# A change to a kernel

A Trainium2 kernel in Tile for eight cores. Each change is traced through the code before it is run; then its result is given, and at the end why.

## The inputs

From the reference program:

~~~python
D_MODEL = 2048
BATCH = 1
SEQ = 256
DEPTH = 1
D_MIX = D_MODEL
D_ATTN = D_MIX // 2
D_SSM = D_MIX - D_ATTN
HEAD_DIM = 128
N_HEADS = D_ATTN // HEAD_DIM
N_KV = 2
HEADS_PER_KV = N_HEADS // N_KV
D_KV = N_KV * HEAD_DIM
CMP_LEN = 32
CMP_STRIDE = 16
CMP_HIDDEN = HEAD_DIM
SEL_BLOCK = 64
N_SELECT = 16
WINDOW = 512
WIN_Q_BLOCK = 128
SEL_Q_BLOCK = 32
N_BUCKETS = 32
MAX_DISTANCE = 128
SSM_GROUP = 16
SSM_GROUPS = D_SSM // SSM_GROUP
SSM_STATE = 64
D_FF = 5632
EPS = 1e-6
N_IN = D_ATTN + 6 * D_KV + 3 * N_HEADS + D_SSM
NEG = -1e30
kernel_name = "hymba_nsa_s5_macaron_block"
~~~

The reference program's inputs, by name, type and shape, before any split over the cores:

~~~text
x: bfloat16 [1, 256, 2048]
ffn1_norm: bfloat16 [1, 2048]
ffn1_w1: bfloat16 [1, 2048, 5632]
ffn1_w3: bfloat16 [1, 2048, 5632]
ffn1_w2: bfloat16 [1, 5632, 2048]
mix_norm: bfloat16 [1, 2048]
w_in: bfloat16 [1, 2048, 3608]
cmp_pe_k: bfloat16 [1, 32, 128]
cmp_w1_k: bfloat16 [1, 4096, 128]
cmp_b1_k: bfloat16 [1, 128]
cmp_w2_k: bfloat16 [1, 128, 128]
cmp_pe_v: bfloat16 [1, 32, 128]
cmp_w1_v: bfloat16 [1, 4096, 128]
cmp_b1_v: bfloat16 [1, 128]
cmp_w2_v: bfloat16 [1, 128, 128]
rel_bias: bfloat16 [32, 8]
ssm_lam_re: bfloat16 [1, 64, 64]
ssm_lam_im: bfloat16 [1, 64, 64]
ssm_log_step: bfloat16 [1, 64]
ssm_b_re: bfloat16 [1, 64, 64, 16]
ssm_b_im: bfloat16 [1, 64, 64, 16]
ssm_c_re: bfloat16 [1, 64, 16, 64]
ssm_c_im: bfloat16 [1, 64, 16, 64]
ssm_d: bfloat16 [1, 1024]
glu_w: bfloat16 [1, 1024, 1024]
glu_b: bfloat16 [1, 1024]
w_out: bfloat16 [1, 2048, 2048]
ffn2_norm: bfloat16 [1, 2048]
ffn2_w1: bfloat16 [1, 2048, 5632]
ffn2_w3: bfloat16 [1, 2048, 5632]
ffn2_w2: bfloat16 [1, 5632, 2048]
final_norm: bfloat16 [2048]
~~~

## The kernel

This version passes the check below. Parts that the changes do not touch are left out, as marked.

~~~python
import math
LOG = []
import ml_dtypes
import numpy as np
import concourse.bass as bass
from concourse import mybir
BF = mybir.dt.bfloat16
HF = mybir.dt.float16
F32 = mybir.dt.float32
ACT = mybir.ActivationFunctionType
ALU = mybir.AluOpType
AX = mybir.AxisListType
MESH = ("core_a", "core_b", "hbm")
NH = 2
T = 256 // NH
EPS = 1e-6
PS = 2.0 ** -6
NEG = -1e30
MAGIC = 12582912.0
GC = math.sqrt(2.0 / math.pi)
L = 8
DEPTH = 2
C = 32
Cn = C // NH
ORDER = ("D1B D2A finA D2B fssA fs2A *6 aA finB *20 nA n2A bA fssB fs2B e1A e5A e2A e6A bB aB sA c5A nB "
         "n2B s2A s3A peA c6A e2B e6B e1B e5B dA yA e3A gA g4A c5B gtB c6B y2A y4A kA gtA dB e3B *4 "
         "g2A qA k2A e4A gB g4B qB hA tA e4B t2A t3A sB h2A h4A kB *33 h3A s2B s3B pA p2A g2B tB "
         "oA k2B zA z2A z3A t2B t3B yB hB *6 wA pB y2B y4B w2A p2B w3A h2B h4B *23 w4A w5A *4 h3B "
         "zB oB TA *6 U0A wB z2B z3B NA N2A w2B w3B U1A E0A X0A w4B w5B U2A U1B NB N2B E1A X1A U0B "
         "E2A X2A U2B U3A E2B X2B U4A E3A X3A U5B E1B X1B F1A E4A X4A U5A F2A E5A X5A U4B U3B E0B X0B F3A "
         "F1B E5B X5B E4B X4B E3B X3B RA OA TB F2B F3B RB OB ")
def input_shard_spec():
    col3 = (None, None, MESH)
    return {
        "ffn1_w1": col3, "ffn1_w3": col3, "ffn1_w2": col3,
        "ffn2_w1": col3, "ffn2_w3": col3, "ffn2_w2": col3,
        "mix_norm": (None, MESH), "ffn2_norm": (None, MESH), "final_norm": (MESH,),
        "rel_bias": (None, MESH),
        "ssm_lam_re": (None, MESH, None), "ssm_lam_im": (None, MESH, None),
        "ssm_log_step": (None, MESH),
        "ssm_b_re": (None, MESH, None, None), "ssm_b_im": (None, MESH, None, None),
        "ssm_c_re": (None, MESH, None, None), "ssm_c_im": (None, MESH, None, None),
        "ssm_d": (None, MESH), "glu_w": col3, "glu_b": (None, MESH), "w_out": col3,
    }
def _buckets():
    d = np.arange(256)
    nf = np.maximum(d, 1).astype(np.float32)
    large = 16 + (np.log(nf / np.float32(16)) / np.float32(math.log(8.0)) * np.float32(16)).astype(np.int32)
    large = np.minimum(large, 31)
    return np.where(d < 16, d, large)
def _consts():
    idn = np.eye(128, dtype=np.float32)
    cst = np.zeros((128, 297), np.float32)
    cst[:, 0:128] = np.eye(128)[::-1]
    s = np.arange(128)
    cst[:, 128:256] = ((s[:, None] // 64) == ((s[None, :] % 32) // 16))
    cst[:, 256:265] = np.arange(9)[None]
    cst[:, 265:297] = 8.0 * np.arange(32)[None]
    oh = np.zeros((33, 512), np.float32)
    bk = _buckets()
    for k in range(512):
        dist = 255 - k
        oh[bk[dist] if dist >= 0 else 32, k] = 1.0
    b = ml_dtypes.bfloat16
    return idn.astype(b), cst.astype(b), oh.astype(b)
def kernel(tc, ins, outs):
    nc = tc.nc
    V, S, G, PE, Q = nc.vector, nc.scalar, nc.gpsimd, nc.tensor, nc.sync
    out = outs[0]
    id_np, cst_np, oh_np = _consts()
    id_d = nc.inline_tensor(id_np, "id_tab")
    cst_d = nc.inline_tensor(cst_np, "cst_tab")
    oh_d = nc.inline_tensor(oh_np, "oh_tab")
    pid = Q.partition_id()
    pG = pid // 4
    pj = pid % 4
    vG = V.partition_id() // 4
    P = tc.tile_pool
    with P(name="w", bufs=1) as wp, P(name="a", bufs=1) as ap, P(name="tmp", bufs=1) as tp, \
            P(name="psA", bufs=4, space=bass.MemoryType.PSUM) as psA, \
            P(name="psB", bufs=3, space=bass.MemoryType.PSUM) as psB, \
            P(name="psW", bufs=1, space=bass.MemoryType.PSUM) as psW, \
            P(name="dr", bufs=1, space=bass.MemoryType.DRAM) as dp:
        def pa(shape, dt=F32, tag="A"):
            pool = psA if tag == "A" else psB
            return pool.tile(shape, dt, tag=tag, name="ps" + tag)
        hr = range(NH)
        rs = [ap.tile([128, 8, 256], HF, name=f"rs{h}") for h in hr]
        hg = [ap.tile([128, 8, 256], HF, name=f"hg{h}") for h in hr]
        ss1 = [ap.tile([128, 8, 1], F32, name=f"ss1_{h}") for h in hr]
        ss2 = [ap.tile([128, 8, 1], F32, name=f"ss2_{h}") for h in hr]
        ss3 = [ap.tile([128, 8, 1], F32, name=f"ss3_{h}") for h in hr]
        nbs = [(0, 7), (7, 8)]
        cpall = [ap.tile([128, 8, 2 * nbs[h][1]], F32, name=f"cpall{h}") for h in hr]
        hall = [[ap.tile([128, 8, 2 * T], HF, name=f"hall{h}_{g}") for g in range(3)] for h in hr]
        def part(h, g, n, dt=None):
            v = hall[h][g][:].rearrange("p r t -> p (r t)")[:, n * 8 * T:(n + 1) * 8 * T]
            if dt is not None:
                v = v.bitcast(dt)
            return v.rearrange("p (r t) -> p r t", r=8)
        def piece(h, i, split=False):
            if split and i // 2 == 1:
                return part(h, 1, i % 2)
            return hall[h][i // 2][:, :, (i % 2) * T:(i % 2) * T + T]
        kvall = [part(h, 1, 0) for h in hr]
        aall = [part(h, 1, 1) for h in hr]
        yall = [part(h, 2, 0, BF) for h in hr]
        sall = [part(h, 2, 1, BF) for h in hr]
        shared = []
        for grp in (hg, hall[0], hall[1], ss1, ss2, ss3, cpall):
            shared += [t[:] for t in grp]
        with tc.collective(replica_groups=[list(range(8))], shared_outs=shared, sems=18 * NH) as cc, \
                tc.manual_schedule():
            semi = [0]
            def send(dst, src, **kw):
                s = cc.sems[semi[0]]
                semi[0] += 1
                inc = cc.remote_dma_broadcast_einops(dst, src, remote_sem=s, **kw)
                cc.wait_inc(s, inc, acquire=[dst])
            def bcast(dst, src):
                f = " ".join("abc"[:len(src.shape) - 1])
                send(dst, src, repeat=f"R p {f} -> S p R {f}")
            def a2a(dst, src):
                send(dst, src, rearrange="R p S f -> S p R f")
            dmas = []
            def ld(o, i, depth=0):
                d = Q.dma_start(out=o, in_=i)
                if depth < 0:
                    return
                if depth:
                    tc.add_manual_dep(d.ins, dmas[-depth].ins.name,
                                      mybir.DependencyInfo(mybir.DependencyClass.Sync, mybir.DependencyReason.DATA),
                                      reason="load queue depth")
                dmas.append(d)
            idb = ap.tile([128, 128], BF, name="idb")
            idf = ap.tile([128, 128], F32, name="idf")
            idh = ap.tile([128, 128], HF, name="idh")
            onesf = ap.tile([128, 128], F32, name="onesf")
            onesb = ap.tile([128, 1], BF, name="onesb")
            mhalf = ap.tile([128, 2], F32, name="mhalf")
            cst = ap.tile([128, 297], BF, name="cst")
            jb = cst[:, 0:128]
            xoT = ap.tile([128, 2, 256], F32, name="xoT")
            h1 = ap.tile([128, 2, 256], F32, name="h1")
            R1 = ap.tile([128, 256], F32, name="R1")
            hid1 = ap.tile([128, NH, 6, T], HF, name="hid1")
            wu = wp.tile([128, 16, 128], BF, name="wu")
            wkv = wp.tile([128, 16, 128], BF, name="wkv")
            wc = wp.tile([128, 16, 67], BF, name="wc")
            wq = wp.tile([128, 16, 128], BF, name="wq")
            ep_ctx = P(name="early", bufs=1)
            ep = ep_ctx.__enter__()
            xr = ep.tile([128, 2, 2048], BF, name="xr")
            g1r = ep.tile([16, 128], BF, name="g1r")
            b1b = ap.tile([128, 2], BF, name="b1b")
            cw2 = ap.tile([128, 2, 128], BF, name="cw2")
            gm = ap.tile([128, 2, 2], BF, name="gm")
            gfb = ap.tile([128, 256], BF, name="gfb")
            lam = ep.tile([128, 2, 4], BF, name="lam")
            lsb = ep.tile([128, 4], BF, name="lsb")
            bcz = ep.tile([128, 2, 4, 2, 16], BF, name="bcz")
            cl = ep.tile([128, 2, 2, 64], BF, name="cl")
            dcol = ap.tile([128, 2], BF, name="dcol")
            rb = ap.tile([33, 1], BF, name="rb")
            ohb = ep.tile([33, 512], BF, name="ohb")
            xo = ep.tile([128, 2, 256], BF, name="xo")
# ... lines 167 to 170 left out
            peT = ap.tile([64, 2, 32], BF, name="peT")
# ... lines 172 to 174 left out
            def w13_tiles(sfx):
                return (wp.tile([128, 16, 768], BF, name="w13a" + sfx, tag="w13a"),
                        wp.tile([128, 16, 640], BF, name="w13b" + sfx, tag="w13b"))
            def w13_loads(w, n1, n3):
                v1 = ins[n1][0].rearrange("(j p) c -> p j c", p=128)
                v3 = ins[n3][0].rearrange("(j p) c -> p j c", p=128)
                res = [[], []]
                for kc in range(4):
                    ks = slice(kc * 4, kc * 4 + 4)
                    res[0].append([(w[0][:, ks, 0:384], v1[:, ks, 0:384]), (w[0][:, ks, 384:768], v3[:, ks, 0:384])])
                    res[1].append([(w[1][:, ks, 0:320], v1[:, ks, 384:704]), (w[1][:, ks, 384:640], v3[:, ks, 384:640])])
                res[1][0].insert(0, (w[1][:, :, 320:384], v3[:, :, 640:704]))
                return res
            def wsl(w, k, i, b):
                if i < 3:
                    return w[0][:, k, b * 384 + i * 128:b * 384 + i * 128 + 128]
                if i < 5:
                    return w[1][:, k, b * 384 + (i - 3) * 128:b * 384 + (i - 3) * 128 + 128]
                return w[1][:, k, 256:384]
            def w2_tiles(sfx):
                return [wp.tile([128, 8, 256], BF, name=f"w2_{i}{sfx}", tag=f"w2_{i}") for i in range(6)]
            def w2_load(w2, nm, depth):
                v = ins[nm][0].rearrange("(r q) c -> q r c", q=704)
                for i in range(6):
                    n = 128 if i < 5 else 64
                    ld(w2[i][0:n, :, :], v[i * 128:i * 128 + n, :, :], depth)
            w13 = w13_tiles("x")
            l1 = w13_loads(w13, "ffn1_w1", "ffn1_w3")
            w2 = w2_tiles("x")
            def small(o, i):
                G.dma_start(out=o, in_=i)
            for a, nm in enumerate(("re", "im")):
                small(lam[:, a, :], ins["ssm_lam_" + nm][0].rearrange("(m two) p -> (two p) m", two=2))
            for two in range(2):
                sl = slice(64 * two, 64 * two + 64)
                small(lsb[sl, :], ins["ssm_log_step"][0].rearrange("(m two) -> two m", two=2)[two, :].partition_broadcast(64))
            for two in range(2):
                sl = slice(64 * two, 64 * two + 64)
                for a, nm in enumerate(("re", "im")):
                    small(bcz[sl, a, :, two, :], ins["ssm_b_" + nm][0].rearrange("(m two) p h -> two p m h", two=2)[two])
            small(rb[0:32, :], ins["rel_bias"][:, :])
            small(ohb[:], oh_d[:, :])
            small(dcol[:, 0:1], ins["ssm_d"].rearrange("o f -> f o"))
            small(dcol[:, 1:2], ins["glu_b"].rearrange("o f -> f o"))
            for a, nm in enumerate(("mix_norm", "ffn2_norm")):
                small(gm[:, a, :], ins[nm][0].rearrange("(m p) -> p m", p=128))
            for a, nm in enumerate(("k", "v")):
                small(b1b[:, a:a + 1], ins["cmp_b1_" + nm].rearrange("o f -> f o"))
            ld(idb[:], id_d[:, :])
            ld(g1r[:], ins["ffn1_norm"][0].rearrange("(j p) -> j p", p=128))
            ld(xr[:, :, 0:512], xv[:, :, 0:512])
            ld(xr[:, :, 512:1024], xv[:, :, 512:1024])
            ld(cst[:], cst_d[:, :])
            for kc in range(4):
                for o, i in l1[0][kc]:
                    ld(o, i, 4)
                if kc < 2:
                    ld(xr[:, :, (kc + 2) * 512:(kc + 3) * 512], xv[:, :, (kc + 2) * 512:(kc + 3) * 512], 3)
                if kc == 1:
                    for a, nm in enumerate(("re", "im")):
                        clv = ins["ssm_c_" + nm][0].rearrange("g h p -> (g h) p")
                        ld(cl[:, a, :, :], clv.unsqueeze(1).broadcast_to([128, 2, 64]), -1)
            for kc in range(4):
                for o, i in l1[1][kc]:
                    ld(o, i, 4)
            ld(xo[:], xv[:, :, bass.ds(pid * 256, 256)], -1)
            for a, nm in enumerate(("k", "v")):
                ld(cw2[:, a, :], ins["cmp_w2_" + nm][0], -1)
            for a, nm in enumerate(("k", "v")):
                ld(peT[32 * a:32 * a + 32, a, :],
                   ins["cmp_pe_" + nm][0].rearrange("l d -> d l")[bass.ds(pj * 32, 32), :], -1)
            ld(gfb[:], ins["final_norm"][:].partition_broadcast(128), -1)
            w2_load(w2, "ffn1_w2", 2)
            win = ins["w_in"][0].rearrange("(j p) c -> p j c", p=128)
            for q_ in range(2):
                ks = slice(8 * q_, 8 * q_ + 8)
                ld(wu[:, ks, :], win[:, ks, bass.ds(2584 + pid * 128, 128)], DEPTH)
            ld(wc[:, :, 0:32], win[:, :, bass.ds(1024 + pG * 128 + pj * 32, 32)], DEPTH)
            ld(wc[:, :, 32:64], win[:, :, bass.ds(1280 + pG * 128 + pj * 32, 32)], DEPTH)
            ld(wc[:, :, 64:67], win[:, :, bass.ds(2560 + pid * 3, 3)], DEPTH)
            def rstd_from(ssq, n):
                ms = tp.tile([128, n], F32, name="ms", tag="ms", bufs=2)
                V.tensor_scalar(ms[:], ssq, PS * PS / 2048.0, PS * PS * EPS, ALU.mult, ALU.add)
                r = tp.tile([128, n], F32, name="rs", tag="rs", bufs=2)
                G.tensor_tensor(r[:], ms[:], mhalf[:, 0:n], op=ALU.pow)
                return r
            def bcast_rows(r, n, R, c0):
                ps = pa([128, n * 128], F32)
                for i in range(n):
                    dg = tp.tile([128, 128], F32, name="dg", tag="dg", bufs=2)
                    V.tensor_scalar(dg[:], idf[:], r[:, i:i + 1], None, ALU.mult)
                    PE.matmul(ps[:, i * 128:(i + 1) * 128], onesf[:], dg[:], start=True, stop=True)
                S.copy(R[:, c0:c0 + n * 128], ps[:])
            def hid_a(psg, psu, Rg, Ru, n, w):
                g_ = tp.tile([128, 256], F32, name="g_", tag="g_", bufs=2)
                V.tensor_tensor(g_[0:n, 0:w], psg, Rg, op=ALU.mult)
                th = tp.tile([128, 256], F32, name="th", tag="th", bufs=2)
                S.activation(th[0:n, 0:w], g_[0:n, 0:w], ACT.Tanh, scale=0.5)
                u_ = tp.tile([128, 256], F32, name="u_", tag="u_", bufs=2)
                V.scalar_tensor_tensor(u_[0:n, 0:w], psu, PS, Ru, ALU.mult, ALU.mult)
                return g_, th, u_
            def hid_b(gu, dst, n, w):
                g_, th, u_ = gu
                V.scalar_tensor_tensor(g_[0:n, 0:w], th[0:n, 0:w], 1.0, g_[0:n, 0:w], ALU.add, ALU.mult)
                gv, uv = g_[0:n, 0:w], u_[0:n, 0:w]
                if w == 256:
                    gv, uv = gv.rearrange("p (h t) -> p h t", h=NH), uv.rearrange("p (h t) -> p h t", h=NH)
                V.tensor_tensor(dst, gv, uv, op=ALU.mult)
            def hid_evict(psg, psu, Rg, Ru, dst, n, w):
                hid_b(hid_a(psg, psu, Rg, Ru, n, w), dst, n, w)
            V.tensor_copy(idf[:], idb[:])
            V.tensor_copy(idh[:], idb[:])
            g1ps = pa([128, 16], BF)
            PE.transpose(g1ps[:], g1r[:], idb[0:16, 0:16])
            g1 = ap.tile([128, 16], F32, name="g1")
            V.tensor_scalar(g1[:], g1ps[:], PS, None, ALU.mult)
            xT = ep.tile([128, 16, 256], HF, name="xT")
            def xtrans(c):
                for kq in (2 * c, 2 * c + 1):
                    ps = pa([128, 2, 256], BF)
                    for k in range(2):
                        for tt in range(2):
                            PE.transpose(ps[:, k, tt * 128:tt * 128 + 128], xr[:, tt, (kq * 2 + k) * 128:(kq * 2 + k + 1) * 128], idb[:])
                    if kq % 2 == 0 or c >= 2:
                        V.tensor_tensor(xT[:, kq * 2:kq * 2 + 2, :], ps[:],
                                        g1[:, kq * 2:kq * 2 + 2].unsqueeze(2).broadcast_to([128, 2, 256]), op=ALU.mult)
                    else:
                        for k in range(2):
                            S.activation(xT[:, kq * 2 + k, :], ps[:, k, :], ACT.Copy, scale=g1[:, kq * 2 + k:kq * 2 + k + 1])
            sq0 = tp.tile([128, 2], F32, name="sq0")
            R0 = R1
            def xstats():
                for tt in range(2):
                    junk = ep.tile([128, 2048], BF, name="junk", tag="jk")
                    S.activation(junk[:], xr[:, tt, :], ACT.Square, accum_out=sq0[:, tt:tt + 1])
                return rstd_from(sq0[:], 2)
            def up1(accs, tiles, ks, korder=True):
                def mm(k, a_, i):
                    for b in range(2 if i < 5 else 1):
                        PE.matmul(a_[:, b * 256:(b + 1) * 256], wsl(w13, k, i, b), xT[:, k, :],
                                  start=(k == 0 and b == 0), stop=(k == 15 and (b == 1 or i == 5)))
                if korder:
                    for k in ks:
                        for a_, i in zip(accs, tiles):
                            mm(k, a_, i)
                else:
                    for a_, i in zip(accs, tiles):
                        for k in ks:
                            mm(k, a_, i)
            def hid1_evict(a_, i):
                if i < 5:
                    hid_evict(a_[:, 0:256], a_[:, 256:512], R0[:], R0[:], hid1[:, :, i, :], 128, 256)
                else:
                    hid_evict(a_[0:64, 0:256], a_[64:128, 0:256], R0[0:64, :], R0[64:128, :], hid1[0:64, :, 5, :], 64, 256)
            dcf = ap.tile([128, 2], F32, name="dcf")
            H = ap.tile([128, 384], BF, name="H")
            cmask = ap.tile([128, 15], F32, name="cmask")
            A = ap.tile([128, 2, 9, 4], F32, name="Apow")
            Gn = ap.tile([128, 2, 9, 128], BF, name="Gn")
            ET = ap.tile([128, 2, 8, 128], BF, name="ET")
            Kd = ap.tile([128, 8, 128], BF, name="Kd")
            cosR = ap.tile([128, NH, 4, Cn], F32, name="cosR")
            sO = ap.tile([128, 2, NH, 4, Cn], F32, name="sO")
            rho = ap.tile([128, 2, 4, Cn], F32, name="rho")
            gmf = ap.tile([128, 2, 2], F32, name="gmf")
            D_ = {}
            def cpow_g():
                cpow, Cm = D_["g"]
                for q0 in (0, 3, 6):
                    cpow(G, Gn, q0, q0 + 3, Cm, 3, "b", True)
                    yield
            def prep():
                def t4(name, n=4):
                    return ep.tile([128, n], F32, name=name)
                lamf = ep.tile([128, 2, 4], F32, name="lamf")
                V.tensor_copy(lamf[:], lam[:])
                lre, lim = lamf[:, 0, :], lamf[:, 1, :]
                st = t4("st")
                S.activation(st[:], lsb[:], ACT.Exp)
                zz, thn = t4("zz"), t4("thn")
                V.tensor_tensor(zz[:], lre, st[:], op=ALU.mult)
                V.scalar_tensor_tensor(thn[:], lim, 1.0 / (2.0 * math.pi), st[:], ALU.mult, ALU.mult)
                magn = ep.tile([128, 9, 4], F32, name="magn")
                V.tensor_tensor(magn[:], zz[:].unsqueeze(1).broadcast_to([128, 9, 4]), cst[:, 256:265].unsqueeze(2).broadcast_to([128, 9, 4]), op=ALU.mult)
# ... lines 359 to 362 left out
                vv = ep.tile([128, 41, 4], F32, name="vv")
                V.tensor_tensor(vv[:], thn[:].unsqueeze(1).broadcast_to([128, 41, 4]), mult, op=ALU.mult)
                trig = ep.tile([128, 3, 41, 4], F32, name="trig")
                rnd = ep.tile([128, 41, 4], F32, name="rnd")
                for a, (sc, of) in enumerate(((1.0, 0.0), (1.0, 0.25), (0.5, 0.0))):
                    va = ep.tile([128, 41, 4], F32, name="va", tag="va", bufs=2)
# ... lines 369 to 397 left out
                Bb = ep.tile([128, 2, 4, 32], F32, name="Bb")
                bt = ep.tile([128, 4, 32], F32, name="bt")
# ... lines 400 to 405 left out
                Bbb = ep.tile([128, 2, 128], BF, name="Bbb")
                V.tensor_copy(Bbb[:], Bb[:].rearrange("p a m x -> p a (m x)"))
                yield
                Cm = ep.tile([128, 2, 4, 32], F32, name="Cm")
# ... lines 410 to 413 left out
                Cn2 = ep.tile([128, 4, 32], F32, name="Cn2")
                V.tensor_scalar(Cn2[:], Cm[:, 1], -1.0, None, ALU.mult)
                En = ep.tile([128, 2, 8, 128], BF, name="En", tag="jk")
                def cpow(E, dst, n0, n, X, nch, tg, conj=False):
                    for q0 in range(n0, n, nch):
# ... lines 419 to 424 left out
                        t1 = ep.tile(shp, F32, name="t1", tag="cp1" + tg)
                        t2 = ep.tile(shp, F32, name="t2", tag="cp2" + tg)
# ... lines 427 to 445 left out
                V.tensor_copy(dcf[:, 0:1], dcol[:, 0:1])
                V.tensor_scalar(dcf[:, 1:2], dcol[:, 1:2], 0.5, None, ALU.mult)
                kps = pa([128, 8, 32], F32)
                for m in range(4):
# ... lines 450 to 456 left out
                for h in hr:
                    jsl = slice(9 + h * Cn, 9 + h * Cn + Cn)
                    V.tensor_copy(cosR[:, h], cosT[:, jsl, :].rearrange("p j m -> p m j"))
                    V.tensor_copy(sO[:, 0, h], sinT[:, jsl, :].rearrange("p j m -> p m j"))
                V.tensor_scalar(sO[:, 1], sO[:, 0], -1.0, None, ALU.mult)
                V.tensor_copy(rho[:], magn[:, 8, :].unsqueeze(1).unsqueeze(3).broadcast_to([128, 2, 4, Cn]))
                V.memset(rho[:, :, :, 0], 0.0)
                yield
            def prep_bias():
                ps = pa([1, 512], F32)
                PE.matmul(ps[:], rb[:], ohb[:], start=True, stop=True)
                wv = ep.tile([1, 512], BF, name="wv")
                S.copy(wv[:], ps[:])
                wvd = dp.tile([1, 512], BF, name="wvd")
# ... lines 471 to 477 left out
                PE.matmul(psm[:], jb, H[:, 159:384:16], start=True, stop=True)
                V.tensor_scalar(cmask[:], psm[:], -1e29, None, ALU.is_gt)
                yield
                V.tensor_scalar(gmf[:], gm[:], PS, None, ALU.mult)
                for mt in range(2):
                    ps = pa([128, 256], BF)
# ... lines 484 to 487 left out
            def send_hg(h, hres, gidx):
                c0 = h * T
                hgs = tp.tile([128, 2, T], HF, name="hgs", tag="hgs", bufs=2)
                V.tensor_tensor(hgs[:], hres[:, :, c0:c0 + T], gmf[:, gidx, :].unsqueeze(2).broadcast_to([128, 2, T]), op=ALU.mult)
                bcast(hg[h][:], hgs[:].rearrange("p m t -> p (m t)"))
            def ss_sq(h, hres):
                c0 = h * T
                sq = tp.tile([128, 2, T], BF, name="sq", tag="sq", bufs=2)
                S.activation(sq[:], hres[:, :, c0:c0 + T], ACT.Square)
                return sq
            def send_ss(h, sq, ssdst):
                ps = pa([128, 1], F32, "B")
                for mt in range(2):
                    PE.matmul(ps[:], sq[:, mt, :], onesb[:], start=(mt == 0), stop=(mt == 1))
                sv = tp.tile([128, 1], F32, name="sv", tag="sv", bufs=2)
                V.tensor_scalar(sv[:], ps[:], PS * PS / 2048.0, PS * PS * EPS / 8.0, ALU.mult, ALU.add)
                bcast(ssdst[:], sv[:])
            def rstd_recv(ssall):
                s = tp.tile([128, 1], F32, name="ssum", tag="ssum", bufs=2)
                V.tensor_reduce(s[:], ssall[:].rearrange("p r f -> p (r f)"), axis=AX.X, op=ALU.add)
                r = tp.tile([128, 1], F32, name="rs1", tag="rs1", bufs=2)
                G.tensor_tensor(r[:], s[:], mhalf[:, 0:1], op=ALU.pow)
                return r
            def rstd_rows(r, h, R):
                ps = pa([128, 128], F32, "B")
                PE.matmul(ps[:], r[:, 0:1].broadcast_to([128, 128]), idf[:], start=True, stop=True)
                S.copy(R[:, h * T:h * T + T], ps[:])
            D = [{}, {}]
            def hid_send(h, i, n):
                dst = piece(h, i, True) if n == 1 else hall[h][i // 2][:]
                bcast(dst, hid1[:, h, i:i + n, :].rearrange("p i t -> p (i t)"))
            def dn(h, rows):
                if 0 in rows:
                    D[h]["dacc"] = pa([128, 2, T], F32, "B")
                for i in rows:
                    kp = 128 if i < 5 else 64
                    src = piece(h, i, True)
                    for r in range(8):
                        for mt in range(2):
                            PE.matmul(D[h]["dacc"][:, mt, :], w2[i][0:kp, r, mt * 128:mt * 128 + 128], src[0:kp, r, :],
                                      start=(i == 0 and r == 0 and mt == 0), stop=(i == 5 and r == 7 and mt == 1))
            def fin1(h):
                sl = slice(h * T, h * T + T)
                V.scalar_tensor_tensor(h1[:, :, sl], D[h]["dacc"][:], 0.25 / PS, xoT[:, :, sl], ALU.mult, ALU.add)
                send_hg(h, h1, 0)
            def run(g, n=1):
                for _ in range(n):
                    next(g)
# ... lines 536 to 555 left out
            bcast_rows(r0, 2, R0, 0)
            for a_, i in zip(accs0, [0, 1, 2]):
                hid1_evict(a_, i)
            for h in hr:
                hid_send(h, 0, 2)
# ... lines 561 to 568 left out
            up1(accs1, [3, 4, 5], range(10, 16), False)
            for a_, i in zip(accs1, [3, 4, 5]):
                hid1_evict(a_, i)
                if i == 3:
                    hid_send(0, 3, 1)
# ... lines 574 to 579 left out
            run(pr, 2)
            ep_ctx.__exit__(None, None, None)
            lp_ctx = P(name="late", bufs=1)
            lp = lp_ctx.__enter__()
            cw = lp.tile([64, 32, 128], BF, name="cw", tag="cw")
            glw = lp.tile([128, 8, 128], BF, name="glw")
            wo = lp.tile([128, 16, 256], BF, name="wo", tag="wo")
            U4 = lp.tile([128, 4, 256], BF, name="U4")
            G.memset(U4[:], 0.0)
            kcz = lp.tile([64, 2, 256], HF, name="kcz")
# ... lines 590 to 611 left out
            pec = lp.tile([128, 2], F32, name="pec")
            def s_pe(h):
                ps = pa([128, 2], F32, "B")
                for l in range(32):
                    PE.matmul(ps[:], cw[:, l, :], peT[:, :, l], start=(l == 0), stop=(l == 31))
                V.tensor_copy(pec[:], ps[:])
            uT = lp.tile([128, 256], BF, name="uT")
            qT = lp.tile([128, 256], HF, name="qT")
            glg = lp.tile([128, 256], F32, name="glg")
            Zs = lp.tile([128, 2, 4], F32, name="Zs")
            Xs = lp.tile([128, 2, 4, 32], BF, name="Xs")
            kvo = lp.tile([128, 4, 256], HF, name="kvo")
            vtok = lp.tile([128, 2, 2, 128], HF, name="vtok")
            kcT = lp.tile([128, 15], HF, name="kcT")
            hcv = lp.tile([128, 2, 15], HF, name="hcv")
            h2 = lp.tile([128, 2, 256], F32, name="h2")
            R2 = R1
            def gelu_a(src, n, w):
                q_ = lp.tile([128, T], F32, name="gq", tag="gq", bufs=3)[:, 0:w]
                V.scalar_tensor_tensor(q_[0:n, :], src, GC * 0.044715, src, ALU.mult, ALU.mult)
                V.scalar_tensor_tensor(q_[0:n, :], q_[0:n, :], GC, src, ALU.add, ALU.mult)
                S.activation(q_[0:n, :], q_[0:n, :], ACT.Tanh)
                return q_
            def gelu_b(q_, src, dst, n):
                V.scalar_tensor_tensor(dst, q_[0:n, :], 1.0, src, ALU.add, ALU.mult)
            SL = [slice(0, T), slice(T, 2 * T)]
            def proj(h, w, M):
                ps = pa([128, T], F32)
                for k in range(16):
                    PE.matmul(ps[0:M, :], w[:, k, 0:M], hg[h][:, k // 2, (k % 2) * 128:(k % 2) * 128 + 128], start=(k == 0), stop=(k == 15))
                return ps
            def s_a(h):
                D[h]["pu"] = proj(h, wu, 128)
            def s_b(h):
                D[h]["pc"] = proj(h, wc, 67)
            def s_d(h):
                D[h]["pk"] = proj(h, wkv, 128)
            def s_q(h):
                D[h]["pq"] = proj(h, wq, 128)
            def s_n(h):
                D[h]["r"] = rstd_recv(ss1[h])
            def s_n2(h):
                rstd_rows(D[h]["r"], h, R1)
            def s_e1(h):
                sl, pu = SL[h], D[h]["pu"]
                V.tensor_tensor(uT[:, sl], pu[:], R1[:, sl], op=ALU.mult)
            def s_e5(h):
                sl = SL[h]
                for m in range(4):
                    msl = slice(32 * m, 32 * m + 32)
                    if m < 2:
                        V.tensor_copy(U4[msl, m, sl], uT[msl, sl])
                    else:
                        S.copy(U4[msl, m, sl], uT[msl, sl])
            def s_e2(h):
                sl, pc = SL[h], D[h]["pc"]
                V.tensor_tensor(kcz[0:32, 0, sl], pc[0:32, :], R1[0:32, sl], op=ALU.mult)
                V.tensor_tensor(kcz[32:64, 1, sl], pc[32:64, :], R1[32:64, sl], op=ALU.mult)
            def s_e6(h):
                sl, pc = SL[h], D[h]["pc"]
                V.tensor_tensor(glg[64:67, sl], pc[64:67, :], R1[64:67, sl], op=ALU.mult)
            def s_e3(h):
                kvs = lp.tile([128, T], HF, name="kvs", tag="kvs", bufs=2)
                V.tensor_tensor(kvs[:], D[h]["pk"][:], R1[:, SL[h]], op=ALU.mult)
                bcast(kvall[h], kvs[:])
            def s_e4(h):
                V.scalar_tensor_tensor(qT[:, SL[h]], D[h]["pq"][:], 128.0 ** -0.5, R1[:, SL[h]], ALU.mult, ALU.mult)
            def s_s(h):
                sl = SL[h]
                sps = pa([128, 2, 4, Cn], F32, "B")
                first = True
                for a in range(2):
                    for i in range(L):
                        for m in range(4):
                            PE.matmul(sps[:, a, m, :], ET[:, a, L - 1 - i, :], U4[:, m, sl].rearrange("p (j i) -> p j i", i=L)[:, :, i],
                                      start=first, stop=(a == 1 and m == 3 and i == L - 1))
                            first = False
                D[h]["sps"] = sps
            def s_s2(h):
                j0, sps = h * Cn, D[h]["sps"]
                tA = tp.tile([128, 2, 4 * Cn], F32, name="tA", tag="tA", bufs=2)
                tB = tp.tile([128, 2, 4 * Cn], F32, name="tB", tag="tB", bufs=2)
                sv_ = sps[:].rearrange("p a m j -> p a (m j)")
                cb = cosR[:, h].rearrange("p m j -> p (m j)").unsqueeze(1).broadcast_to([128, 2, 4 * Cn])
                s0 = sO[:, 0, h].rearrange("p m j -> p (m j)").unsqueeze(1).broadcast_to([128, 2, 4 * Cn])
                V.tensor_tensor(tA[:], sv_, cb, op=ALU.mult)
                V.tensor_tensor(tB[:], sv_, s0, op=ALU.mult)
                V.tensor_tensor(tA[:, 0], tA[:, 0], tB[:, 1], op=ALU.add)
                V.tensor_tensor(tA[:, 1], tA[:, 1], tB[:, 0], op=ALU.subtract)
                t4_ = tA[:].rearrange("p a (m j) -> p a m j", m=4)
                if h > 0:
                    tC = tp.tile([128, 2, 4], F32, name="tC", tag="tC")
                    V.tensor_tensor(tC[:], Zs[:], rho[:, :, :, 1], op=ALU.mult)
                    V.tensor_tensor(t4_[:, :, :, 0], t4_[:, :, :, 0], tC[:], op=ALU.add)
                D[h]["tA"], D[h]["tB"] = tA, tB
            def s_s3(h):
                j0, tA, tB = h * Cn, D[h]["tA"], D[h]["tB"]
                cb = cosR[:, h].rearrange("p m j -> p (m j)").unsqueeze(1).broadcast_to([128, 2, 4 * Cn])
                zt = tp.tile([128, 2, 4 * Cn], F32, name="zt", tag="zt", bufs=2)
                V.tensor_tensor_scan(zt[:].rearrange("p a f -> p (a f)"), rho[:].rearrange("p a m j -> p (a m j)"),
                                     tA[:].rearrange("p a f -> p (a f)"), 0.0, ALU.mult, ALU.add)
                if h == 0:
                    V.tensor_copy(Zs[:], zt[:].rearrange("p a (m j) -> p a m j", m=4)[:, :, :, Cn - 1])
                V.tensor_tensor(tA[:], zt[:], cb, op=ALU.mult)
                V.tensor_tensor(tB[:], zt[:], sO[:, :, h].rearrange("p a m j -> p a (m j)"), op=ALU.mult)
                for a in range(2):
                    V.tensor_tensor(Xs[:, a, :, j0:j0 + Cn], tA[:, a].rearrange("p (m j) -> p m j", m=4),
                                    tB[:, 1 - a].rearrange("p (m j) -> p m j", m=4), op=ALU.add)
            def s_c5(h):
                n0, nb = nbs[h]
                cps = pa([128, 2, nb], F32)
                for l in range(32):
                    q0 = 16 * n0 + l
                    PE.matmul(cps[:], cw[:, l, :], kcz[:, :, q0:q0 + 16 * (nb - 1) + 1:16], start=(l == 0), stop=(l == 31))
                D[h]["cps"] = cps
            def s_c6(h):
                nb, cps = nbs[h][1], D[h]["cps"]
                cpv = tp.tile([128, 2, nb], F32, name="cpv", tag="cpv", bufs=2)
                V.tensor_tensor(cpv[:], cps[:], pec[:].unsqueeze(2).broadcast_to([128, 2, nb]), op=ALU.add)
                bcast(cpall[h][:], cpv[:].rearrange("p a n -> p (a n)"))
# ... lines 732 to 745 left out
            def s_y2(h):
                yps = D[h]["yps"]
                ys = tp.tile([128, T], BF, name="ys", tag="ys", bufs=2)
                yf = lp.tile([128, T], F32, name="yf", tag="yf", bufs=2)
                S.copy(yf[:], yps[:].rearrange("p j i -> p (j i)"))
                D[h]["ys"], D[h]["yf"] = ys, yf
                D[h]["yq"] = gelu_a(yf[:], 128, T)
            def s_y4(h):
                ys = D[h]["ys"]
                gelu_b(D[h]["yq"], D[h]["yf"][:], ys[:], 128)
                bcast(yall[h], ys[:])
            def s_k(h):
                sl = SL[h]
                V.tensor_copy(kvo[:, :, sl], kvall[h][:, bass.ds(vG * 4, 4), :])
            def s_k2(h):
                sl = SL[h]
                psv = pa([128, 2, 128], HF, "B")
                for b in range(2):
                    PE.transpose(psv[:, b, :], kvo[:, 2 * b + 1, sl], idh[:])
                S.copy(vtok[:, :, h, :], psv[:])
            def s_gt(h):
                sl = SL[h]
                psg = pa([128, 3], F32, "B")
                PE.transpose(psg[:], glg[64:67, sl], idf[64:67, 64:67])
                gt = tp.tile([128, 3], F32, name="gt", tag="gt", bufs=2)
                S.activation(gt[:], psg[:], ACT.Tanh, scale=0.5)
                V.tensor_scalar(gt[:], gt[:], 0.5, 0.5, ALU.mult, ALU.add)
                D[h]["gt"] = gt
            def s_t(h):
                sl, ns = SL[h], 128 * (h + 1)
                sp2 = pa([128, 2, 256], F32, "B")
                hb_ = H[:, 128 - 128 * h:128 - 128 * h + ns]
                PE.matmul(sp2[:, :, 0:ns], jb, hb_.unsqueeze(1).broadcast_to([128, 2, ns]), start=True, stop=False)
                for b in range(2):
                    PE.matmul(sp2[:, b, 0:ns], qT[:, sl], kvo[:, 2 * b, 0:ns], start=False, stop=(b == 1))
                D[h]["sp2"] = sp2
            def s_t2(h):
                ns, sp2, gt = 128 * (h + 1), D[h]["sp2"], D[h]["gt"]
                mx = tp.tile([128, 2], F32, name="mx", tag="mx", bufs=2)
                V.tensor_reduce(mx[:], sp2[:, :, 0:ns], axis=AX.X, op=ALU.max, negate=True)
                sm = tp.tile([128, 2], F32, name="sm", tag="sm", bufs=2)
                pb = lp.tile([128, 2, 256], HF, name="pb", tag="pb", bufs=2)
                for b in range(2):
                    S.activation(pb[:, b, 0:ns], sp2[:, b, 0:ns], ACT.Exp, bias=mx[:, b:b + 1], accum_out=sm[:, b:b + 1])
                D[h]["pb"], D[h]["sm"] = pb, sm
            def s_t3(h):
                sm, gt = D[h]["sm"], D[h]["gt"]
                V.tensor_scalar(sm[:], sm[:], 1e-30, None, ALU.max)
                V.reciprocal(sm[:], sm[:])
                dgs = lp.tile([128, 2, 128], HF, name="dgs", tag="dgs", bufs=2)
                for b in range(2):
                    V.tensor_scalar(dgs[:, b, :], idh[:], sm[:, b:b + 1], gt[:, 1 + b:2 + b], ALU.mult, ALU.mult)
                D[h]["dgs"] = dgs
            def s_p(h):
                pb, dgs = D[h]["pb"], D[h]["dgs"]
                pst = pa([128, 2, 2, 128], F32, "B")
                for b in range(2):
                    for s_ in range(h + 1):
                        PE.matmul(pst[:, b, s_, :], pb[:, b, s_ * 128:s_ * 128 + 128], dgs[:, b, :],
                                  start=(b == 0 and s_ == 0), stop=(b == 1 and s_ == h))
                D[h]["pst"] = pst
            def s_p2(h):
                pst = D[h]["pst"]
                pT = lp.tile([128, 2, 2, 128], HF, name="pT", tag="pT", bufs=2)
                S.copy(pT[:, :, 0:h + 1, :], pst[:, :, 0:h + 1, :])
                D[h]["pT"] = pT
            def s_g(h):
                n0, nb = nbs[h]
                hs_ = tp.tile([128, 2, nb], F32, name="chs", tag="chs", bufs=2)
                hsum = tp.tile([128, 2 * nb], F32, name="hsum", tag="hsum", bufs=2)
                V.tensor_reduce(hsum[:], cpall[h][:, bass.ds(vG * 4, 4), :].rearrange("p r f -> p f r"), axis=AX.X, op=ALU.add)
                V.tensor_tensor(hs_[:], hsum[:].rearrange("p (a n) -> p a n", a=2), b1b[:].unsqueeze(2).broadcast_to([128, 2, nb]), op=ALU.add)
                D[h]["hs"] = hs_
                D[h]["gq"] = gelu_a(hs_[:].rearrange("p a n -> p (a n)"), 128, 2 * nb)
            def s_g4(h):
                n0, nb = nbs[h]
                V.scalar_tensor_tensor(hcv[:, :, n0:n0 + nb], D[h]["gq"].rearrange("p (a n) -> p a n", a=2), 1.0, D[h]["hs"][:], ALU.add, ALU.mult)
            def s_g2(h):
                n0, nb = nbs[h]
                nn = n0 + nb
                psk = pa([128, nb], F32)
                PE.matmul(psk[:], cw2[:, 0, :], hcv[:, 0, n0:n0 + nb], start=True, stop=True)
                V.tensor_scalar(kcT[:, n0:n0 + nb], psk[:], 0.5, None, ALU.mult)
                psv2 = pa([15, 128], F32)
                PE.matmul(psv2[0:nn, :], hcv[:, 1, 0:nn], cw2[:, 1, :], start=True, stop=True)
                vcb = lp.tile([15, 128], HF, name="vcb", tag="vcb", bufs=2)
                V.tensor_scalar(vcb[0:nn, :], psv2[0:nn, :], 0.5, None, ALU.mult)
                D[h]["vcb"] = vcb
            def s_h(h):
                sl, nn = SL[h], sum(nbs[h])
                psc = pa([128, 15], F32, "B")
                o_ = 159 - 128 * h
                PE.matmul(psc[:, 0:nn], jb, H[:, o_:o_ + 16 * (nn - 1) + 1:16], start=True, stop=False)
                PE.matmul(psc[:, 0:nn], qT[:, sl], kcT[:, 0:nn], start=False, stop=True)
                D[h]["psc"] = psc
            def s_h2(h):
                nn, psc, gt = sum(nbs[h]), D[h]["psc"], D[h]["gt"]
                mxc = tp.tile([128, 1], F32, name="mxc", tag="mxc", bufs=2)
                V.tensor_reduce(mxc[:], psc[:, 0:nn], axis=AX.X, op=ALU.max, negate=True)
                smc = tp.tile([128, 1], F32, name="smc", tag="smc", bufs=2)
                sc_ = tp.tile([128, 15], F32, name="sc_", tag="sc_", bufs=2)
                pcb = tp.tile([128, 15], HF, name="pcb", tag="pcb", bufs=2)
                D[h]["smc"], D[h]["sc"], D[h]["pcb"] = smc, sc_, pcb
                if h == 0:
                    S.activation(sc_[:, 0:nn], psc[:, 0:nn], ACT.Exp, bias=mxc[:])
                else:
                    S.activation(sc_[:, 0:nn], psc[:, 0:nn], ACT.Exp, bias=mxc[:], accum_out=smc[:])
            def s_h4(h):
                nn, gt, smc, sc_, pcb = sum(nbs[h]), D[h]["gt"], D[h]["smc"], D[h]["sc"], D[h]["pcb"]
                if h == 0:
                    V.tensor_tensor(sc_[:, 0:nn], sc_[:, 0:nn], cmask[:, 0:nn], op=ALU.mult)
                    V.tensor_reduce(smc[:], sc_[:, 0:nn], axis=AX.X, op=ALU.add)
                V.tensor_scalar(smc[:], smc[:], 1e-30, None, ALU.max)
                V.reciprocal(smc[:], smc[:])
                V.tensor_scalar(pcb[:, 0:nn], sc_[:, 0:nn], smc[:], gt[:, 0:1], ALU.mult, ALU.mult)
            def s_h3(h):
                nn, pcb = sum(nbs[h]), D[h]["pcb"]
                pstc = pa([15, 128], HF, "B")
                PE.transpose(pstc[0:nn, :], pcb[:, 0:nn], idh[:])
                pcT = tp.tile([15, 128], HF, name="pcT", tag="pcT", bufs=2)
                S.copy(pcT[0:nn, :], pstc[0:nn, :])
                D[h]["pcT"] = pcT
            def s_o(h):
                nn, vcb, pcT, pT = sum(nbs[h]), D[h]["vcb"], D[h]["pcT"], D[h]["pT"]
                aps = pa([128, T], F32)
                first = True
                for b in range(2):
                    for s_ in range(h + 1):
                        PE.matmul(aps[:], vtok[:, b, s_, :], pT[:, b, s_, :], start=first, stop=False)
                        first = False
                PE.matmul(aps[:], vcb[0:nn, :], pcT[0:nn, :], start=False, stop=True)
                asb = lp.tile([128, T], HF, name="asb", tag="asb", bufs=2)
                S.activation(asb[:], aps[:], ACT.Copy, scale=4.0)
                bcast(aall[h], asb[:])
            def s_z(h):
                zps = pa([128, T], F32)
                for r in range(8):
                    PE.matmul(zps[:], glw[:, r, :], yall[h][:, r, :], start=(r == 0), stop=(r == 7))
                D[h]["zps"] = zps
            def s_z2(h):
                zps, ys = D[h]["zps"], D[h]["ys"]
                zt2 = tp.tile([128, T], F32, name="zt2", tag="zt2", bufs=2)
                S.activation(zt2[:], zps[:], ACT.Tanh, bias=dcf[:, 1:2], scale=0.25)
                D[h]["zt2"] = zt2
            def s_z3(h):
                ssb = lp.tile([128, T], BF, name="ssb", tag="ssb", bufs=2)
                V.scalar_tensor_tensor(ssb[:], D[h]["zt2"][:], 1.0, D[h]["ys"][:], ALU.add, ALU.mult)
                bcast(sall[h], ssb[:])
            def wo_mm(h, src, k0, first):
                for k in range(8):
                    for mt in range(2):
                        PE.matmul(D[h]["wacc"][:, mt, :], wo[:, k0 + k, mt * 128:(mt + 1) * 128], src[:, k, :],
                                  start=(first and k == 0 and mt == 0), stop=(not first and k == 7 and mt == 1))
            def s_w(h):
                D[h]["wacc"] = pa([128, 2, T], F32)
                wo_mm(h, aall[h], 0, True)
            def s_w2(h):
                wo_mm(h, sall[h], 8, False)
            def s_w3(h):
                V.scalar_tensor_tensor(h2[:, :, SL[h]], D[h]["wacc"][:], 0.25, h1[:, :, SL[h]], ALU.mult, ALU.add)
                send_hg(h, h2, 1)
            def s_w4(h):
                D[h]["sq"] = ss_sq(h, h2)
            def s_w5(h):
                send_ss(h, D[h]["sq"], ss2[h])
            h2t = lp.tile([128, 2, 256], F32, name="h2t")
            def f_n(h):
                D[h]["r"] = rstd_recv(ss2[h])
            def f_t(h):
                ps = pa([128, 2, 128], F32, "B")
                for mt in range(2):
                    PE.transpose(ps[:, mt, :], h2[:, mt, SL[h]], idf[:])
                S.copy(h2t[:, h, :], ps[:].rearrange("p a b -> p (a b)"))
            def f_u(h, i):
                a_ = D[h]["u%d" % i] = pa([128, 2, T], F32)
                for b in range(2 if i < 5 else 1):
                    for k in range(16):
                        PE.matmul(a_[:, b, :], wsl(w13n, k, i, b), hg[h][:, k // 2, (k % 2) * 128:(k % 2) * 128 + 128],
                                  start=(k == 0 and b == 0), stop=(k == 15 and (b == 1 or i == 5)))
            hid2 = [hid1[:, h] for h in hr]
            def f_e(h, i):
                a_, sl = D[h]["u%d" % i], SL[h]
                Rs = R2[:, sl]
                if i < 5:
                    D[h]["gu%d" % i] = hid_a(a_[:, 0, :], a_[:, 1, :], Rs, Rs, 128, T)
                else:
                    D[h]["gu%d" % i] = hid_a(a_[0:64, 0, :], a_[64:128, 0, :], Rs[0:64, :], Rs[64:128, :], 64, T)
            def f_x(h, i):
                n = 128 if i < 5 else 64
                hid_b(D[h]["gu%d" % i], hid2[h][0:n, i, :], n, T)
                D[h].setdefault("hdone", set()).add(i)
                if i ^ 1 in D[h]["hdone"]:
                    i0 = i - i % 2
                    bcast(hall[h][i // 2][:], hid2[h][:, i0:i0 + 2, :].rearrange("p i t -> p (i t)"))
            def f_d(h, g):
                if g == 0:
                    D[h]["facc"] = pa([128, 256], F32, "B")
                for i in (2 * g, 2 * g + 1):
                    kp = 128 if i < 5 else 64
                    for r in range(8):
                        PE.matmul(D[h]["facc"][:], piece(h, i)[0:kp, r, :], w2n[i][0:kp, r, :],
                                  start=(i == 0 and r == 0), stop=(i == 5 and r == 7))
            fdst = hg
            def f_r(h):
                ps = D[h]["facc"]
                V.scalar_tensor_tensor(h2t[:, h, :], ps[:], 0.25 / PS, h2t[:, h, :], ALU.mult, ALU.add)
                jk = tp.tile([128, 256], F32, name="jk", tag="jk2", bufs=2)
                s3 = tp.tile([128, 1], F32, name="s3", tag="s3", bufs=2)
                S.activation(jk[:], h2t[:, h, :], ACT.Square, accum_out=s3[:])
                fs = lp.tile([128, 256], HF, name="fs", tag="fs", bufs=2)
                V.scalar_tensor_tensor(fs[:], h2t[:, h, :], PS, gfb[:], ALU.mult, ALU.mult)
                sv = tp.tile([128, 1], F32, name="sv3", tag="sv", bufs=2)
                V.tensor_scalar(sv[:], s3[:], PS * PS / 2048.0, PS * PS * EPS / 8.0, ALU.mult, ALU.add)
                bcast(ss3[h][:], sv[:])
                bcast(fdst[h][:], fs[:])
            def f_o(h):
                r = rstd_recv(ss3[h])
                ov = lp.tile([128, 8, 256], BF, name="osb", tag="cw" if h else "wo")
                S.activation(ov[:, 6:8, :], fdst[h][:, 6:8, :], ACT.Copy, scale=r[:, 0:1])
                V.tensor_scalar(ov[:, 0:6, :], fdst[h][:, 0:6, :], r[:, 0:1], None, ALU.mult)
                Q.dma_start(out=out[0, h * 128:(h + 1) * 128, :], in_=ov[:].rearrange("p r c -> p (r c)"))
            steps = {"D1": lambda h: dn(h, (0, 1, 2)), "D2": lambda h: dn(h, (3, 4, 5)),
                     "fin": fin1, "fss": lambda h: D[h].__setitem__("sq", ss_sq(h, h1)), "fs2": lambda h: send_ss(h, D[h]["sq"], ss1[h]),
                     "pe": s_pe, "a": s_a, "b": s_b, "d": s_d, "q": s_q, "n": s_n, "e1": s_e1, "e2": s_e2, "e3": s_e3, "e4": s_e4,
                     "s": s_s, "s2": s_s2, "c5": s_c5, "c6": s_c6, "y": s_y, "y2": s_y2, "k": s_k, "k2": s_k2, "gt": s_gt, "t": s_t,
                     "t2": s_t2, "p": s_p, "p2": s_p2, "g": s_g, "g2": s_g2, "h": s_h, "h2": s_h2, "h3": s_h3, "o": s_o,
                     "z": s_z, "z2": s_z2, "w": s_w, "w2": s_w2, "w3": s_w3, "w4": s_w4,
                     "N": f_n, "N2": lambda h: rstd_rows(D[h]["r"], h, R2), "n2": s_n2, "e5": s_e5, "e6": s_e6, "s3": s_s3, "y4": s_y4, "t3": s_t3, "g4": s_g4, "h4": s_h4, "z3": s_z3, "w5": s_w5, "T": f_t, "F1": lambda h: f_d(h, 0), "F2": lambda h: f_d(h, 1), "F3": lambda h: f_d(h, 2), "R": f_r, "O": f_o}
            for i_ in range(6):
                steps["U%d" % i_] = lambda h, i=i_: f_u(h, i)
                steps["E%d" % i_] = lambda h, i=i_: f_e(h, i)
                steps["X%d" % i_] = lambda h, i=i_: f_x(h, i)
            warm_ps = psW.tile([128, 128], F32, name="warm_ps")
            def warm(n):
                for _ in range(n):
                    PE.matmul(warm_ps[:], idb[:], idb[:], start=True, stop=True)
            for st in ORDER.split():
                if st[0] == "*":
                    warm(int(st[1:]))
                    continue
                LOG.append((st, nc.next_id()))
                steps[st[:-1]]("AB".index(st[-1]))
            LOG.append(('end', nc.next_id()))
            lp_ctx.__exit__(None, None, None)
~~~

## The check

Each version is built for the chip and then run in the instruction-level simulator with its race detector on. The run must end, and the outputs must be finite and agree with the reference within bounds. A version can fail by a data race, a semaphore race, a deadlock, NaN or inf, wrong values, a read of memory that it has not written, or a refusal by the build. The simulator fills memory that was never written with NaN and refuses most reads of bytes that still belong to an earlier tile. Tile gives a tile its slot at its first write; tiles of one tag take their slots in the order in which the code first writes them, while other ready work may be reordered; a deadlock over slots is found when the kernel is built.

## Change 1, to the kernel above

~~~diff
--- before.py
+++ after.py
@@ -22,13 +22,13 @@
 DEPTH = 2
 C = 32
 Cn = C // NH
-ORDER = ("D1B D2A finA D2B fssA fs2A *6 aA finB *20 nA n2A bA fssB fs2B e1A e5A e2A e6A bB aB sA c5A nB "
-         "n2B s2A s3A peA c6A e2B e6B e1B e5B dA yA e3A gA g4A c5B gtB c6B y2A y4A kA gtA dB e3B *4 "
-         "g2A qA k2A e4A gB g4B qB hA tA e4B t2A t3A sB h2A h4A kB *33 h3A s2B s3B pA p2A g2B tB "
-         "oA k2B zA z2A z3A t2B t3B yB hB *6 wA pB y2B y4B w2A p2B w3A h2B h4B *23 w4A w5A *4 h3B "
-         "zB oB TA *6 U0A wB z2B z3B NA N2A w2B w3B U1A E0A X0A w4B w5B U2A U1B NB N2B E1A X1A U0B "
-         "E2A X2A U2B U3A E2B X2B U4A E3A X3A U5B E1B X1B F1A E4A X4A U5A F2A E5A X5A U4B U3B E0B X0B F3A "
-         "F1B E5B X5B E4B X4B E3B X3B RA OA TB F2B F3B RB OB ")
+ORDER = ("D1B D2A finA fssA D2B fs2A finB nA fssB aA fs2B nB n2A e1A bA e5A bB n2B e2A e2B e6B e6A sA c5A "
+         "aB s2A s3A peA c5B c6A e1B e5B gtA dA c6B sB dB e3A gA g4A s2B gB e3B qA gtB s3B yA g2A "
+         "kA y2A g4B qB kB e4A e4B y4A yB y2B g2B hA tA tB t2A y4B k2A zA h2A t2B hB t3A pA p2A "
+         "h4A t3B h3A z2A h2B zB oA pB z3A k2B h4B p2B h3B oB wA z2B w2A z3B w3A w4A wB w5A w2B w3B "
+         "TA w4B TB w5B U2A NA N2A NB U0B U1A N2B U0A E2A E1A U2B U1B X2A E0B U5A E0A X1A E1B U5B U3B "
+         "X0A X0B E5A U3A X1B X5A E2B E3B X2B F1A X3B U4A E3A X3A E5B U4B E4A F1B F2A X4A F2B E4B X4B X5B "
+         "F3A RA F3B RB OA OB ")
 def input_shard_spec():
     col3 = (None, None, MESH)
     return {
@@ -265,12 +265,13 @@
                     V.tensor_scalar(dg[:], idf[:], r[:, i:i + 1], None, ALU.mult)
                     PE.matmul(ps[:, i * 128:(i + 1) * 128], onesf[:], dg[:], start=True, stop=True)
                 S.copy(R[:, c0:c0 + n * 128], ps[:])
-            def hid_a(psg, psu, Rg, Ru, n, w):
-                g_ = tp.tile([128, 256], F32, name="g_", tag="g_", bufs=2)
+            def hid_a(psg, psu, Rg, Ru, n, w, pool=None, bufs=2):
+                pool = pool or ep
+                g_ = pool.tile([128, w], F32, name="g_", tag="g_", bufs=bufs)
                 V.tensor_tensor(g_[0:n, 0:w], psg, Rg, op=ALU.mult)
-                th = tp.tile([128, 256], F32, name="th", tag="th", bufs=2)
+                th = pool.tile([128, w], F32, name="th", tag="th", bufs=bufs)
                 S.activation(th[0:n, 0:w], g_[0:n, 0:w], ACT.Tanh, scale=0.5)
-                u_ = tp.tile([128, 256], F32, name="u_", tag="u_", bufs=2)
+                u_ = pool.tile([128, w], F32, name="u_", tag="u_", bufs=bufs)
                 V.scalar_tensor_tensor(u_[0:n, 0:w], psu, PS, Ru, ALU.mult, ALU.mult)
                 return g_, th, u_
             def hid_b(gu, dst, n, w):
@@ -927,9 +928,9 @@
                 a_, sl = D[h]["u%d" % i], SL[h]
                 Rs = R2[:, sl]
                 if i < 5:
-                    D[h]["gu%d" % i] = hid_a(a_[:, 0, :], a_[:, 1, :], Rs, Rs, 128, T)
+                    D[h]["gu%d" % i] = hid_a(a_[:, 0, :], a_[:, 1, :], Rs, Rs, 128, T, lp, 4)
                 else:
-                    D[h]["gu%d" % i] = hid_a(a_[0:64, 0, :], a_[64:128, 0, :], Rs[0:64, :], Rs[64:128, :], 64, T)
+                    D[h]["gu%d" % i] = hid_a(a_[0:64, 0, :], a_[64:128, 0, :], Rs[0:64, :], Rs[64:128, :], 64, T, lp, 4)
             def f_x(h, i):
                 n = 128 if i < 5 else 64
                 hid_b(D[h]["gu%d" % i], hid2[h][0:n, i, :], n, T)
~~~

### Trace

1. The diff, hunk by hunk.
 - `ORDER` is replaced. It has the same step names in a new interleaving, and no `*n` token remains. It touches tags A (4 banks) and B (3 banks), the bank of `psW`, the rotating tags, and the shared `hg`, `hall`, `ss*`, `cpall`.
 - `hid_a` gains `pool=None, bufs=2`. Its tiles `g_`, `th`, `u_` move from `tp` to `ep` by default and become `[128, w]`.
 - `f_e` passes `lp, 4`, so the late tiles are `[128, 128]` with four slots per tag.

2. Names and lifetime of `ep` in `hid_a`. `pool = pool or ep` reads `ep` when called. The printed early calls go through `hid1_evict`, all before `ep_ctx.__exit__`. After it, only `f_e` calls `hid_a`, and it passes `lp`, which is entered before the `ORDER` loop. Lines 536 to 555, 561 to 568 and 574 to 579 are left out, but they too precede the exit. No printed use of a closed pool.

3. Shapes. Early w=256: `[128, 256]`, as before. Late w=T=128: the tile is `[128, 128]`, accesses are `[0:n, 0:128]`, and n is 128 or 64. `hid_b` takes its rearrange branch only for `w == 256`. In bounds, with unchanged engines and operand memories.

4. Space. `tp` loses 3 tags x 2 x 1024 = 6144 bytes per partition. `ep` gains 3 x 2 x 1024 = 6144, `lp` gains 3 x 4 x 512 = 6144. `ep` and `lp` are open one after the other, so each phase's total is unchanged.

5. Do four late slots suffice? Live E-without-X: E2A 1, E1A 2, X2A 1, E0B 2, E0A 3, X1A 2, E1B 3, X0A 2, X0B 1, E5A 2, X1B 1, X5A 0, E2B 1, E3B 2, X2B 1, X3B 0, E3A 1, X3A 0, E5B 1, E4A 2, X4A 1, E4B 2, X4B 1, X5B 0. The peak is 3. Even in strict rotation the fifth (E1B) takes E2A's slot after X2A, and the seventh (E2B) takes E0B's after X0B. Two slots would have been too few; four hold.

6. Tag A in the U phase. Both `wacc` are gone (w3A, w3B) before U2A. U2A, U0B, U1A, U0A make 4; E2A, E1A bring 2; U2B, U1B 4; E0B 3; U5A 4; E0A, E1B 2; U5B, U3B 4; E5A 3; U3A 4; E2B, E3B 2; U4A 3; E3A, E5B 1; U4B 2; E4A, E4B 0. It never reaches five.
 Would fixed rotation break it, since U1B comes before E0B? The old order has U4A before E1B while U1B, four A-tiles back, is live. That alone does not show it, but slots go to whichever is free, and a count of 4 is enough.

7. Tag A earlier. aA 1, e1A 0, bA and bB 2, e6B and e6A 0. c5A 1, aB 2, c5B 3, c6A 2, e1B 1, dA 2, c6B 1, dB 2, e3A 1, e3B 0. qA 1; yA at most 2 (`s_y` is partly left out, its tag unseen); g2A adds two brief tiles, at most 4. y2A frees y; qB makes 2; e4A, e4B 0. Then zA 1, z2A 0, zB 1, oA 2 briefly, oB the same, wA 2, z2B 1, w3A 0, wB 1, w3B 0. No overflow.

8. Tag B. The two `dacc` 2, finA 1, fs2A 2 briefly, finB 0. sA 1, s2A 0, with peA and gtA brief; sB 1, s2B 0. hA, tA, tB make 3, then t2A brings 2 before k2A needs its slot. h2A 1, t2B 0, hB 1, pA 2, p2A 1, h3A 2 briefly, h2B 0, pB 1, k2B 2 briefly, p2B 0. Later TA and TB are brief, and the two `facc` make 2. The dangerous spot is three live with k2A next, and t2A is placed before it.

9. Is each producer before its consumer? c5A after e2A; c5B (columns 112 to 255) after both e2; c6A after peA; s2B (`Zs`) after s3A; gA after c6A; gB after c6B; g2A after g4A; g2B after g4B; kA and kB after e3A and e3B; tB, which reads `kvo` 0:256, after both k; hA after g2A, e4A; h4A after gtA; oA after k2A, p2A, h3A, g2A; oB after k2B, p2B, h3B; zA after y4A; w2A after z3A; wB after oB; NA after w5A; E2A after N2A; E0B after N2B; F1A after X0A and X1A; F2A after X2A and X3A; F3A after X4A and X5A; the B steps alike; RA after TA. yA stands after s3A and s3B. Every dependency points backwards in the one program, so in-order engines on eight identical cores have no printed cycle.

10. Remaining rotating tags. `gq` (3): gA, g4A, gB, y2A, g4B, y4A, y2B, y4B, peak 2. `rs1` (2): nA, nB both live before n2A, exactly 2; NA is consumed by N2A before NB. `sq`: one live at a time. `ys`, `pb`, `dgs`, `pT`, `vcb`, `gt`: one tile per half in two slots. `osb` takes tag `wo` after w2B and tag `cw` after c5B.

11. Can a remote write arrive over a peer's read? `e3A` overwrites `hall[0][1]`, read in D1 and D2; the sender needs `ss1` from all cores, sent after `fin1(0)` consumed `dacc`. `w3A` overwrites `hg[0]`; the sender has `aall[0]` from all cores, sent after oA, which follows aA, bA, dA, qA on TensorE. The Trainium skill states that matmuls start and complete in program order, so those reads are over.
 `f_x` overwrites `kvall`, `aall`, `yall`, `sall`; the sender holds R2 from everyone's `ss2`, sent after w3, itself after k on VectorE and z, w, w2 on TensorE. `fs` overwrites `hg[h]` only after all X of that half, hence all U. Half B matches by index.

12. Semaphores. Each send takes a fresh entry: 14 printed late sends per half plus those of `hid_send`, partly left out, against 18 per half. Pairs in `f_x` fire once each: half 0 after X0A, X3A, X4A; half 1 after X1B, X3B, X5B. The assignment order is the same on every core.

13. The removed warm-ups. `warm_ps` is now never written. A tile takes its slot at its first write, so it takes none. The warm matmuls fed nothing and no wait rested on them. What the builder does with an untouched tile is not shown.

14. Weighing. PSUM peaks are exactly 4 and 3, tile slots hold, space is neutral, and all reads follow their writes. The riskiest new access is U1B taking a fourth A bank while U0B and U0A are unread; E2A and E1A, listed just before it, free the two banks needed. The forecast is a pass, with residual risk in the left-out lines.

Verdict before the run: it passes the check (chance of passing: 85 in 100).

### Result

The version passed the check.

## Why change 1 passed

A near version deadlocked:

~~~text
concourse.bass_interp.DeadlockException: Deadlock detected!
Tile g__2245 (needed by I-2246, InstTensorTensor from kernel.py::270) is waiting for a slot of tag 'g_' (without tag= or offset=, a tile's tag is its name) of pool 'tmp' (bufs=2); all of that tag's slots are held by g__2193, g__2200.
Tile psA_2304 (needed by I-2305, InstMatmult from kernel.py::923) is waiting for a slot of tag 'A' of pool 'psA' (bufs=4); all of that tag's slots are held by psA_2159, psA_2211, psA_2252, psA_2286.
If the tiles on a line above must be live at the same time, raise bufs= for their tag or give some of them another tag.
[cut]
~~~

From that version to this one:

~~~diff
--- before.py
+++ after.py
@@ -23,11 +23,11 @@
 C = 32
 Cn = C // NH
-ORDER = ("D1B D2A finA fssA D2B fs2A finB fssB aA nA fs2B n2A bA e1A e6A nB e2A aB bB n2B e1B e5A c5A e2B "
-         "gtA peA e6B c6A c5B c6B e5B gA sA dA s2A g4A gtB e3A dB gB s3A sB g4B s2B qA e4A e3B g2A "
-         "kA yA s3B hA qB y2A h2A tA t2A kB e4B g2B k2A y4A yB hB h4A tB y2B t3A pA h2B p2A h3A "
-         "t2B y4B zA k2B oA t3B pB z2A h4B z3A p2B h3B zB oB z2B z3B wA w2A w3A TA w4A wB w2B w5A "
-         "w3B w4B U2A NA w5B TB N2A NB U0A U1A E2A X2A U0B E0A E1A N2B U1B E0B U2B U5A U3A X0A X1A E1B "
-         "U5B E2B X1B E5A E3A U4A F1A X0B U3B X5A E5B X3A E4A F2A U4B X2B X4A E3B X5B X3B F3A F1B E4B F2B "
-         "X4B F3B RA OA RB OB ")
+ORDER = ("D1B D2A finA fssA D2B fs2A finB nA fssB aA fs2B nB n2A e1A bA e5A bB n2B e2A e2B e6B e6A sA c5A "
+         "aB s2A s3A peA c5B c6A e1B e5B gtA dA c6B sB dB e3A gA g4A s2B gB e3B qA gtB s3B yA g2A "
+         "kA y2A g4B qB kB e4A e4B y4A yB y2B g2B hA tA tB t2A y4B k2A zA h2A t2B hB t3A pA p2A "
+         "h4A t3B h3A z2A h2B zB oA pB z3A k2B h4B p2B h3B oB wA z2B w2A z3B w3A w4A wB w5A w2B w3B "
+         "TA w4B TB w5B U2A NA N2A NB U0B U1A N2B U0A E2A E1A U2B U1B X2A E0B U5A E0A X1A E1B U5B U3B "
+         "X0A X0B E5A U3A X1B X5A E2B E3B X2B F1A X3B U4A E3A X3A E5B U4B E4A F1B F2A X4A F2B E4B X4B X5B "
+         "F3A RA F3B RB OA OB ")
 def input_shard_spec():
     col3 = (None, None, MESH)
@@ -266,10 +266,11 @@
                     PE.matmul(ps[:, i * 128:(i + 1) * 128], onesf[:], dg[:], start=True, stop=True)
                 S.copy(R[:, c0:c0 + n * 128], ps[:])
-            def hid_a(psg, psu, Rg, Ru, n, w):
-                g_ = tp.tile([128, 256], F32, name="g_", tag="g_", bufs=2)
+            def hid_a(psg, psu, Rg, Ru, n, w, pool=None, bufs=2):
+                pool = pool or ep
+                g_ = pool.tile([128, w], F32, name="g_", tag="g_", bufs=bufs)
                 V.tensor_tensor(g_[0:n, 0:w], psg, Rg, op=ALU.mult)
-                th = tp.tile([128, 256], F32, name="th", tag="th", bufs=2)
+                th = pool.tile([128, w], F32, name="th", tag="th", bufs=bufs)
                 S.activation(th[0:n, 0:w], g_[0:n, 0:w], ACT.Tanh, scale=0.5)
-                u_ = tp.tile([128, 256], F32, name="u_", tag="u_", bufs=2)
+                u_ = pool.tile([128, w], F32, name="u_", tag="u_", bufs=bufs)
                 V.scalar_tensor_tensor(u_[0:n, 0:w], psu, PS, Ru, ALU.mult, ALU.mult)
                 return g_, th, u_
@@ -928,7 +929,7 @@
                 Rs = R2[:, sl]
                 if i < 5:
-                    D[h]["gu%d" % i] = hid_a(a_[:, 0, :], a_[:, 1, :], Rs, Rs, 128, T)
+                    D[h]["gu%d" % i] = hid_a(a_[:, 0, :], a_[:, 1, :], Rs, Rs, 128, T, lp, 4)
                 else:
-                    D[h]["gu%d" % i] = hid_a(a_[0:64, 0, :], a_[64:128, 0, :], Rs[0:64, :], Rs[64:128, :], 64, T)
+                    D[h]["gu%d" % i] = hid_a(a_[0:64, 0, :], a_[64:128, 0, :], Rs[0:64, :], Rs[64:128, :], 64, T, lp, 4)
             def f_x(h, i):
                 n = 128 if i < 5 else 64
~~~

The weakest point is the SwiGLU tail, where an E step (`hid_a`) opens `g_`, `th`, `u_` and the matching X step (`hid_b`) last reads them. The new `ORDER` keeps several E steps open: at `X2A E0B U5A E0A X1A E1B`, E1A, E0B and E0A are live together, and after X1A so are E0B, E0A and E1B. The peak is three. `f_e` passes `lp, 4`, so every E step finds a slot.

The near version had `tag="g_", bufs=2` in `tp` and the order `X2A U0B E0A E1A N2B U1B E0B`, with X0A and X1A listed later. By the order of ids, g__2193 and g__2200 are E0A's and E1A's tiles, and g__2245 is E0B's (likely; the message gives no step names). I-2246, the first VectorE instruction of E0B, waits for a slot that only X0A or X1A can free, and both stand behind it. The psA line follows from this: U0B, U1B, U2B and U5A hold the four banks and U3A waits, because E0B cannot drain.

Two slots would also fail under the passing `ORDER`, at E0A (not run). The deciding rule, that an instruction waits for a free slot of its tag, is in the message. The kernel before the change had two slots, but its `ORDER` runs each E's X before the next E.

On a chip. No chip run of this version is shown, and a pass in the simulator leaves that open.

The trace in hindsight. The forecast was right. Step 5 decided it: its running count, peak 3 against four slots, recounts correctly, and its remark that two slots "would have been too few" is what the near version's message shows for its own order. Steps 6 to 8 recount to peaks of 4 and 3, step 4's 6144 bytes hold on each side, and step 12's 14 late sends per half are right. 

Step 14 names the A bank at U1B as the riskiest access, while the near failure began at `g_`; step 5 had closed that place. Steps 2, 7 and 12 lean partly on left-out lines. The result settles those doubts for the build and the simulator, and also step 13's: an untouched `warm_ps` is accepted.

To carry over. When a reordering separates the step that first writes a rotating tile from the step that last reads it, count the live tiles of that tag along the new order and compare the peak with `bufs`, for SBUF scratch tags as well as PSUM banks.
